# A change to a kernel

A Trainium2 kernel in raw Bass for eight cores. Each change is traced through the code before it is run; then its result is given, and at the end why.

## The inputs

From the reference program:

~~~python
D_MODEL = 1024
BATCH = 1
SEQ = 1024
DEPTH = 1
CONV_CH = D_MODEL
CONV_WIDTH = 31
HEAD_DIM = 128
HEADS_PER_GROUP = 4
ATTN_GROUPS = ((128, 1), (512, 4), (2048, 16))
N_GROUPS = len(ATTN_GROUPS)
N_ATTN_HEADS = HEADS_PER_GROUP * N_GROUPS
ATTN_WIDTH = N_ATTN_HEADS * HEAD_DIM
ATTN_OUT_WIDTH = HEADS_PER_GROUP * HEAD_DIM
BLOCK = 128
D_FF = 2816
EPS = 1e-6
IN_WIDTH = 2 * CONV_CH + 3 * ATTN_WIDTH + 2 * D_MODEL
kernel_name = "hybrid_conformer_dilated_attn_block"
_drawn_inputs = setup_inputs
def setup_inputs(seed: int = 0) -> dict:
    key = jax.random.key(seed)
    ks = jax.random.split(key, 24)
    def w(k, shape, fan_in):
        return jax.random.normal(k, shape, jnp.float32) * (fan_in ** -0.5)
    def gain(k, shape):
        return 1.0 + 0.02 * jax.random.normal(k, shape, jnp.float32)
    def small(k, shape):
        return 0.02 * jax.random.normal(k, shape, jnp.float32)
    Lr = DEPTH
    return {
        "x": jax.random.normal(ks[0], (BATCH, SEQ, D_MODEL), jnp.float32),
        "ffn1_norm": gain(ks[1], (Lr, D_MODEL)),
        "ffn1_w_gate": w(ks[2], (Lr, D_MODEL, D_FF), D_MODEL),
        "ffn1_w_up": w(ks[3], (Lr, D_MODEL, D_FF), D_MODEL),
        "ffn1_w_down": w(ks[4], (Lr, D_FF, D_MODEL), D_FF),
        "mix_norm": gain(ks[5], (Lr, D_MODEL)),
        "w_in": w(ks[6], (Lr, D_MODEL, IN_WIDTH), D_MODEL),
        "conv_dw_kernel": w(ks[7], (Lr, CONV_WIDTH, CONV_CH), CONV_WIDTH),
        "conv_dw_bias": small(ks[8], (Lr, CONV_CH)),
        "conv_ln_gain": gain(ks[9], (Lr, CONV_CH)),
        "conv_ln_bias": small(ks[10], (Lr, CONV_CH)),
        "conv_w_out": w(ks[11], (Lr, CONV_CH, D_MODEL), CONV_CH),
        "attn_w_out": w(ks[12], (Lr, ATTN_OUT_WIDTH, D_MODEL), ATTN_OUT_WIDTH),
        "w_o": w(ks[13], (Lr, D_MODEL, D_MODEL), D_MODEL),
        "ffn2_norm": gain(ks[14], (Lr, D_MODEL)),
        "ffn2_w_gate": w(ks[15], (Lr, D_MODEL, D_FF), D_MODEL),
        "ffn2_w_up": w(ks[16], (Lr, D_MODEL, D_FF), D_MODEL),
        "ffn2_w_down": w(ks[17], (Lr, D_FF, D_MODEL), D_FF),
        "final_norm": gain(ks[18], (D_MODEL,)),
    }
def setup_inputs(seed=0):
    import zlib
    import numpy as np
    out = dict(_drawn_inputs(seed))
    spreads = {}
    factors = {'ffn1_norm': 6.014,
     'mix_norm': 6.257,
     'conv_dw_bias': 34.26,
     'conv_ln_gain': 172.755,
     'conv_ln_bias': 177.68,
     'ffn2_norm': 28.902,
     'final_norm': 24.284}
    for name, (base, spread) in spreads.items():
        noise = np.random.default_rng([zlib.crc32(name.encode()), seed]).standard_normal(out[name].shape)
        drawn = base * np.exp(spread * noise) if base else spread * noise
        out[name] = __import__('jax').numpy.asarray(drawn.astype(out[name].dtype))
    for name, factor in factors.items():
        out[name] = (out[name] * factor).astype(out[name].dtype)
    return out
~~~

## The kernel

This version passes the check below. Parts that the changes do not touch are left out, as marked.

~~~python
from contextlib import ExitStack
import numpy as np
import concourse.bass as bass
from concourse import mybir
F32 = mybir.dt.float32
F32R = mybir.dt.float32r
ALU = mybir.AluOpType
ACT = mybir.ActivationFunctionType
AXX = mybir.AxisListType.X
CORES = 8
P = 128
SEQ = 1024
D_MODEL = 1024
KT = D_MODEL // P
D_FF = 2816
FT = D_FF // P
TAPS = 31
# ... lines 18 to 26 left out
TOKENS = 704
# ... lines 28 to 41 left out
FIRST_TILE = tuple(sum(CHUNKS[:c]) for c in range(len(CHUNKS)))
GRANULE = 512
# ... lines 44 to 49 left out
    for _i in range(_n):
# ... lines 51 to 61 left out
N_LOADS = len(LOADS)
LANDED = []
for _d, (_, _w) in enumerate(LOADS):
    _n = 32 if _w == STAGE else 16
    LANDED.append(_n + (LANDED[_d - 2] if _d >= 2 else 0))
F_OPS = []
for _d, (_g, _w) in enumerate(LOADS):
    _down = [_c for _c in range(len(CHUNKS)) if _d - D_DOWN[_c] in (0, 1)]
    _wide = CHUNKS[_down[0]] * P if _down else GRANULE
    _at = 0 if _w == STAGE else 3
    _first = 0
    while _first < _w:
# ... lines 74 to 76 left out
        F_OPS.append((_d, _at + _first, _g + _first, _n, _wide))
# ... lines 78 to 100 left out
for _n in range(len(FF2) + 1):
    if _n < len(FF2):
        S_UP2.append(_take(KT if FF2[_n] == 512 else KT // 2))
    if _n >= 1:
        S_DOWN2.append(_take(FF2[_n - 1] // P))
N_SLABS = _next
N_DMAS = N_SLABS // 2
SLAB = 1024
# ... lines 109 to 115 left out
for _d in range(N_DMAS):
# ... lines 117 to 120 left out
    _free.append(_slot)
    _before = [_e for _e in range(_d) if SLOT[_e] == _slot]
    SLOT.append(_slot)
    LAST_IN_SLOT.append(_before[-1] if _before else None)
    LOAD_NUMBER.append(len(_before) + 1)
# ... lines 126 to 144 stand in the diff
        BANK_USES.append(BANK_USES[-8])
    B_DOWN.append(len(BANK_USES))
    for _j in range(KT):
        BANK_USES += [("down", KT * _c + _j)] * 2
BANK_FROM = len(BANK_USES) % 8
N_DOWN1 = KT * len(CHUNKS)
# ... lines 151 to 157 stand in the diff
        def sem(name):
            return ctx.enter_context(nc.semaphore(name))
# ... lines 160 to 166 stand in the diff
        slopes = alloc("slopes", [P, N_SLOPES])
        eps = alloc("eps", [P, 1])
        scores_odd = alloc("scores_odd", [P, KEYS])
        rstd = scores_odd[:, 0:TOKENS]
# ... lines 171 to 176 left out
        row_sq = alloc("row_sq", [P, 2, 2])
        row_rstd = alloc("row_rstd", [P, 2])
        with ExitStack() as model:
            h_hi = alloc("h_hi", [P, KT, TOKENS], F32R, model)
# ... lines 181 to 186 stand in the diff
            a_hi = alloc("a_hi", [P, SLOTS, P], F32R, attention)
            a_lo = alloc("a_lo", [P, SLOTS, P], F32R, attention)
            n_hi = alloc("n_hi", [P, KT, P], F32R, attention)
            n_lo = alloc("n_lo", [P, KT, P], F32R, attention)
            late_raw = alloc("late_raw", [P, 2, 2 * SLAB], F32, attention)
            alloc("attention_rest", [P, 2 * KT * TOKENS - KEYS - 2 * D_MODEL - 2 * SLOTS * P - 2 * KT * P - 4 * SLAB], F32,
# ... lines 193 to 197 left out
        with ExitStack() as second:
            last_raw = alloc("last_raw", [P, 3, 2 * SLAB], F32, second)
            alloc("attention_place", [P, 2 * KT * TOKENS - 6 * SLAB], F32, second)
            f2_hi = alloc("f2_hi", [P, FT, P], F32R, second)
            f2_lo = alloc("f2_lo", [P, FT, P], F32R, second)
# ... lines 203 to 208 stand in the diff
            f_lo = alloc("f_lo", [P, max(CHUNKS), TOKENS], F32R, ffn1)
            squares2 = alloc("squares2", [P, 2, TOKENS], F32, ffn1)
            gbuf, hid = squares2[:, 0], squares2[:, 1]
            acc = alloc("acc", [P, TOKENS], F32, ffn1)
            half_sum = acc[:, :].rearrange("p (h t) -> p h t", h=2)
        with ExitStack() as mixer:
            with ExitStack() as convolution:
                z = alloc("z", [P, KT, 2, CONV_EACH], F32, convolution)
            with ExitStack() as squares:
                y_square = alloc("y_square", [P, KT, P], F32, squares)
            alloc("z_place", [P, KT, 2, CONV_EACH], F32, mixer)
            with ExitStack() as gating:
                u_gate = alloc("u_gate", [P, 2, 2 * CONV_EACH], F32, gating)
                u_val = alloc("u_val", [P, 2, 2 * CONV_EACH], F32, gating)
            with ExitStack() as queries:
                q_tok = alloc("q_tok", [P, 2, SLOTS * P], F32, queries)
            scores_even = alloc("scores_even", [P, KEYS], F32, mixer)
            s_buf = (scores_even, scores_odd)
            ln_rstd = alloc("ln_rstd", [P, P], F32, mixer)
            k_t = [alloc(f"k_t{g}", [P, SLOTS, BLOCKS[g] * P], F32, mixer) for g in range(GROUPS)]
            q_t = [alloc(f"q_t{g}", [P, SLOTS, P], F32, mixer) for g in range(GROUPS)]
            own_hi = alloc("own_hi", [P, KT, P], F32R, mixer)
            own_lo = alloc("own_lo", [P, KT, P], F32R, mixer)
        with ExitStack() as last:
            mix_a = alloc("mix_a", [P, D_MODEL], F32, last)
            mix = alloc("mix", [P, D_MODEL], F32, last)
            m_hi = alloc("m_hi", [P, KT, P], F32R, last)
            sq_row = alloc("sq_row", [P, 512], F32, last)
            alloc("ln_place", [P, 2 * KT * 2 * CONV_EACH // 2 + KEYS + P - 3 * D_MODEL - 512], F32, last)
            key_raw = alloc("key_raw", [P, 2, 2 * SLAB], F32, last)
            m_lo = alloc("m_lo", [P, KT, P], F32R, last)
            x2 = alloc("x2", [P, D_MODEL], F32, last)
            h2_hi = alloc("h2_hi", [P, KT, P], F32R, last)
            h2_lo = alloc("h2_lo", [P, KT, P], F32R, last)
            g2 = alloc("g2", [P, 2, 512], F32, last)
        ps = ctx.enter_context(nc.psum_tensor("ps", [P, 8, 512], F32))
        def pair(b):
            return ps[:, b % 8:b % 8 + 2, 0:PART]
# ... lines 247 to 250 left out
        def parts(ap):
            return ap.rearrange("p (h t) -> p h t", h=2)
        def conv_columns(ap):
            return ap[:, NEAR:TOKENS].rearrange("p (s j) -> p s j", s=2)[:, :, CONV_FROM:NEAR_EACH]
# ... lines 255 to 268 left out
        first_landed = [sem(f"first_landed{i}") for i in range(3)]
        taps_loaded, first_added = sem("taps_loaded"), sem("first_added")
        load_landed = [sem(f"load_landed{i}") for i in range(2)]
# ... lines 272 to 275 left out
            sem("w_made"))
        first_act, second_act = sem("first_act"), sem("second_act")
        normed, t1_made, t3_made, t2_made, t4_made = (
# ... lines 279 to 285 stand in the diff
        prep_rounded, prep_ready = sem("prep_rounded"), sem("prep_ready")
        squared, square_added = sem("squared"), sem("square_added")
        mean_ready, rooted, rstd_ready = sem("mean_ready"), sem("rooted"), sem("rstd_ready")
        gate_ready, gate_scaled, gate_act, gate_weighted = (
            sem("gate_ready"), sem("gate_scaled"), sem("gate_act"), sem("gate_weighted"))
        up_ready, hid_made, f_rounded, f_ready = sem("up_ready"), sem("hid_made"), sem("f_rounded"), sem("f_ready")
# ... lines 292 to 322 left out
        def flat(ap):
            return ap.rearrange("p a b -> p (a b)")
        def raw_slot(d):
            n = SLOT[d]
            if n < N_RAW:
                return flat(raw[:, 4 * n:4 * n + 4, :])
# ... lines 329 to 337 left out
        def ring_slab(w, s):
            at = (G_END + 2 * s) % RING
            return flat(w[:, at:at + 2, :])
        def staged(d, first, n, wide=GRANULE):
            at = STAGE * (d % 2) + first
            return raw[:, at:at + n, 0:wide]
        def ringed(w, g, n, wide=GRANULE):
            return w[:, g % RING:g % RING + n, 0:wide]
        def spare(d):
            return flat(staged(d, 0, 3))[:, 0:4 * PART].rearrange("p (k t) -> p k t", k=4)
        first_part, second_part = slice(0, PART), slice(PART, TOKENS)
# ... lines 349 to 359 left out
        row_temp = squares2[:, :, :].rearrange("p a (h t) -> p (a h) t", h=2)
        def form_temp(n):
            if n == FORM_B11:
                return row_temp
            return spare({FORM_T1: 0, FORM_T3: 1, FORM_T2: 0, FORM_B21: 1, FORM_T4: 0, FORM_B22: 1}[n])
        block = ctx.enter_context(nc.Block())
# ... lines 366 to 373 stand in the diff
                if d < len(X_BEFORE):
# ... lines 375 to 381 stand in the diff
                    if d == D_TILE[PLAIN]:
                        sp.wait_ge(form_ready, FORM_T4 + 1)
                    elif d == D_TILE[PLAIN] + 1:
                        sp.wait_ge(form_ready, FORM_B22 + 1)
                    sp.dma_start(flat(staged(d, 1, 1)), w_slabs[d][:, 0:GRANULE]).then_inc(load_landed[d % 2], 16)
                    sp.dma_start(flat(staged(d, 4, 3)), w_slabs[d][:, GRANULE:4 * GRANULE]).then_inc(load_landed[d % 2], 16)
                else:
                    sp.dma_start(flat(staged(d, 3, 4)), w_slabs[d]).then_inc(load_landed[d % 2], 16)
                if d == 4:
                    sp.dma_start(slopes[:, :], slopes_in).then_inc(slopes_loaded, 16)
            for d in range(N_DMAS):
                if d < N_RAW:
                    sp.wait_ge(granule_split, sum(LOADS[min(N_LOADS - 2 + d, N_LOADS - 1)]))
                else:
                    if d == EXTRA_FROM[0]:
                        sp.wait_ge(v_ready, sum(BLOCKS))
                    if d == EXTRA_FROM[1]:
                        sp.wait_ge(scores_ready, SLOTS * GROUPS)
                    if d == EXTRA_FROM[2]:
                        sp.wait_ge(n_ready, 1)
                    if d == EXTRA_FROM[3]:
                        sp.wait_ge(yc_gated, 4)
                        sp.wait_ge(ya_gated, 2)
                    if LAST_IN_SLOT[d] is not None:
                        sp.wait_ge(slab_split, 2 * LAST_IN_SLOT[d] + 2)
                sp.dma_start(raw_slot(d), w_slabs[N_LOADS + d]).then_inc(slab_loaded[SLOT[d]], 16)
                if d == 2 * N_RAW:
                    sp.wait_ge(product_ready, 7 * (FT - PLAIN))
                    sp.dma_start(dist[:, :], dists).then_inc(dist_loaded, 16)
            for h in range(2):
                sp.wait_ge(final_made[h], 1)
                sp.dma_start(out[:, h * 512:(h + 1) * 512], mix[:, h * 512:(h + 1) * 512]).then_inc(out_stored, 16)
            sp.wait_ge(out_stored, 32)
# ... lines 415 to 421 stand in the diff
                    pool.wait_ge(mean_ready, 1)
                    pool.wait_ge(w_made, FT - PLAIN)
                    p.tensor_copy(acc[:, :], squares2[:, i % 2]).then_inc(square_added, 1)
                else:
                    pool.wait_ge(square_added, i)
                    p.tensor_tensor(acc[:, :], acc[:, :], squares2[:, i % 2], ALU.add).then_inc(square_added, 1)
# ... lines 428 to 432 left out
            for i in range(KT):
                pool.wait_ge(u_gated, i + 1)
                pool.wait_ge(u_scaled, 2 * i + 2)
                p.tensor_tensor(z[:, i].rearrange("p s j -> p (s j)"), u_val[:, i % 2], u_gate[:, i % 2],
                                ALU.mult).then_inc(z_made, 1)
            pool.wait_ge(o_ready, SLOTS)
            pool.wait_ge(gates_ready, 4)
            pool.dma_start(gain_row[:, :], final_gain.to_broadcast([P, D_MODEL])).then_inc(gain_loaded, 16)
        @block.tensor
        def _(pe):
# ... lines 443 to 452 left out
            def wait_bank(b):
                if b >= 8:
                    what, n = BANK_USES[b - 8]
                    freed = {"gate": gate_scaled, "up": hid_made, "down": down_added, "mean": rooted, "P6": u2_made,
                             "P1": first_gate, "P7": u3_made, "P5": w_made, "P4": c21_made}[what]
                    pe.wait_ge(freed, n + 1)
            def both_parts(b, g, k, moving, start, stop):
                hi, lo = w_hi[:, g % RING, cols(k)], w_lo[:, g % RING, cols(k)]
                m_hi, m_lo = moving
                dst = [pair(b)[:, h] for h in range(2)]
# ... lines 463 to 471 left out
            def statistics(n, dst):
                pe.wait_ge(const_loaded, 16)
                pe.wait_ge(square_added if n else first_added, KT)
                for h in range(2):
                    end = pe.matmul(dst(h), mean_ones, acc[:, cols(h, PART)], start=True, stop=True)
                return end
            for k in range(KT):
# ... lines 479 to 481 left out
                for part, start in ((w_hi, k == 0), (w_lo, False)):
                    for w in range(2):
                        for h in range(2):
                            pe.matmul(pair(B_TILE[0] + 2 * w)[:, h], part[:, g, cols(2 * w + k % 2)],
                                      h_hi[:, k, cols(h, PART)], start=start, stop=False)
                pe.wait_ge(prep_ready, k + 1)
                for w, done in enumerate((gate_ready, up_ready)):
                    for h in range(2):
                        end = pe.matmul(pair(B_TILE[0] + 2 * w)[:, h], w_hi[:, g, cols(2 * w + k % 2)],
# ... lines 491 to 502 stand in the diff
                        if k % 4 == 0:
                            first.then_inc(granule_used, 4 if g == 4 else 1)
                    end.then_inc(done, 1)
# ... lines 506 to 517 left out
            def seven_products(i):
                g, b, n = G_TILE[i], B_TILE[i], i - PLAIN
# ... lines 520 to 535 left out
            def down_part(c, j, first_f, end_f):
                n, b, g = CHUNKS[c], B_DOWN[c] + 2 * j, G_DOWN[c] + j
                if first_f == 0:
                    wait_bank(b)
                    if BANK_USES[b - 8] != BANK_USES[b - 7]:
# ... lines 541 to 584 left out
            end.then_inc(mean_ready, 1)
# ... lines 586 to 778 left out
            for n, (j, half) in enumerate(WO_ORDER):
# ... lines 780 to 797 left out
                elif j == 2:
                    turn_residual(0)
            def hidden_chunk(n):
# ... lines 801 to 804 left out
                for k in range(KT):
# ... lines 806 to 812 left out
                    elif k == (4 if n == 1 else 0):
# ... lines 814 to 854 left out
                if n + 2 < len(FF2):
                    hidden_chunk(n + 2)
            last_down_chunk(len(FF2) - 1)
# ... lines 858 to 868 stand in the diff
                    d, at, first, n, wide = F_OPS[ops_done[0]]
                    if d == 0 and at < 6:
                        act.wait_ge(first_landed[at - 3], 16)
                    else:
                        act.wait_ge(load_landed[d % 2], LANDED[d])
                    if LOADS[d][1] == STAGE:
                        made = 2 if at < 2 else 1 if at < 4 else 0 if at < 6 else 3
                        if made:
                            act.wait_ge(sums_made, 3 * (D_TILE.index(d) - PLAIN) + made)
                    if first + n > RING:
                        act.wait_ge(granule_used, first + n - RING)
                    a.activation(ringed(w_hi, first, n, wide), staged(d, at, n, wide), ACT.Copy).then_inc(granule_rounded, n)
                    ops_done[0] += 1
            def split_until(n):
                split_to(G_END)
# ... lines 884 to 889 left out
                        act.wait_ge(granule_used, G_END + 2 * s + 2 - RING)
                    a.activation(ring_slab(w_hi, s), raw_slab(s), ACT.Copy).then_inc(slab_rounded, 1)
                    done[0] = s + 1
# ... lines 893 to 908 stand in the diff
            a.activation(parts(rstd[:, :]), pair(B_TILE[0] + 4), ACT.Sqrt, bias=eps[:, :]).then_inc(rooted, 1)
            def round_form(n):
                a.activation(form_hi(n), form_temp(n), ACT.Copy).then_inc(form_rounded, 1)
            def round_hidden1(i):
                act.wait_ge(hid_made, i + 1)
                a.activation(f_hi[:, i - FIRST_TILE[chunk_of(i)]], hid, ACT.Copy).then_inc(f_rounded, 1)
            def chunk_of(i):
                return max(c for c in range(len(CHUNKS)) if FIRST_TILE[c] <= i)
            def second_gate(i):
                act.wait_ge(w_made, i - PLAIN + 1)
                a.activation(gbuf[:, second_part], gbuf[:, second_part], ACT.Silu).then_inc(second_act, 1)
            for i in range(PLAIN):
                split_to(G_TILE[i] + RING)
                act.wait_ge(gate_scaled, i + 1)
                a.activation(gbuf, gbuf, ACT.Silu).then_inc(gate_act, 1)
# ... lines 924 to 926 left out
                split_to(G_TILE[i] + 2 + RING)
# ... lines 928 to 941 left out
            for c, n in enumerate(CHUNKS):
                for i in range(max(PLAIN, FIRST_TILE[c]), FIRST_TILE[c] + n):
                    if i > FIRST_TILE[c]:
                        second_gate(i - 1)
                    split_to(G_TILE[i] + STAGE + 2)
                    if i > FIRST_TILE[c]:
                        round_hidden1(i - 1)
                    split_to(G_TILE[i] + STAGE + 4)
                    act.wait_ge(product_ready, 7 * (i - PLAIN) + 2)
                    act.wait_ge(hid_made, i)
                    a.activation(gbuf[:, first_part], part_bank(B_TILE[i] + 1), ACT.Copy).then_inc(p1_kept, 1)
                    split_to(G_TILE[i] + STAGE + 6)
                    split_to(G_TILE[i] + STAGE + 7)
                    act.wait_ge(first_gate, i - PLAIN + 1)
                    a.activation(gbuf[:, first_part], gbuf[:, first_part], ACT.Silu).then_inc(first_act, 1)
                if c:
                    second_gate(FIRST_TILE[c] + n - 1)
                    split_to(G_DOWN[c] + KT)
                    round_hidden1(FIRST_TILE[c] + n - 1)
                for j in range(KT):
                    split_to(G_DOWN[c] + j + RING)
                    if c == len(CHUNKS) - 1:
                        act.wait_ge(down_added, KT * c + j + 1)
                        square(1, j)
                        split_until((j + 1) // 2 + 1)
            at_slab(S_V[2][1])
            act.wait_ge(mean_ready, 2)
# ... lines 969 to 1058 left out
            a.activation(y_square[:, :, :], y[:, :, :], ACT.Square).then_inc(y_squared, 1)
# ... lines 1060 to 1070 left out
            for i in range(KT):
                a.activation(y[:, i, :], y[:, i, :], ACT.Silu, scale=vec[:, V_LNG + i:V_LNG + i + 1],
                             bias=vec[:, V_LNB + i:V_LNB + i + 1]).then_inc(y_act, 1)
# ... lines 1074 to 1086 left out
            for j in range(4):
                at_slab(S_WO + WO_LAST[j + 1] if j < 3 else S_UP2[0] + 2)
                act.wait_ge(x2_turned, j + 1)
                for k in (2 * j, 2 * j + 1):
                    a.activation(h2_hi[:, k, :], quarter(TURN_BANK[j])[:, k % 2 * P:k % 2 * P + P], ACT.Copy,
                                 scale=vec[:, V_NORM2 + k:V_NORM2 + k + 1]).then_inc(h2_rounded, 1)
            def row_norm(n, made, per_half):
                for h in range(2):
# ... lines 1095 to 1097 left out
                    a.activation(sq_row[:, :], x2[:, h * 512:(h + 1) * 512], ACT.Square,
# ... lines 1099 to 1135 left out
        def _(dve):
# ... lines 1137 to 1139 left out
            def split_to(g):
                while ops_done[0] < len(F_OPS) and F_OPS[ops_done[0]][2] < g:
                    d, at, first, n, wide = F_OPS[ops_done[0]]
                    dve.wait_ge(granule_rounded, first + n)
                    v.tensor_tensor(ringed(w_lo, first, n, wide), staged(d, at, n, wide),
                                    ringed(w_hi, first, n, wide).bitcast(F32), ALU.subtract).then_inc(granule_split, n)
                    ops_done[0] += 1
            def split_until(n):
                split_to(G_END)
# ... lines 1149 to 1155 left out
            def prep(n, d, gain):
                g = vec[:, gain + d:gain + d + 1]
                if n:
                    v.tensor_scalar(h_hi[:, d], x_t[:, d], g, None, ALU.mult).then_inc(prep_rounded, 1)
# ... lines 1160 to 1179 stand in the diff
            dve.wait_ge(rstd_ready, 1)
            def normalise(dst, k0, n, part):
                for k in range(n):
                    v.scalar_tensor_tensor(dst[:, k], x_t[:, k0 + k, part], vec[:, V_NORM1 + k0 + k:V_NORM1 + k0 + k + 1],
                                           rstd[:, part], ALU.mult, ALU.mult).then_inc(normed, 1)
# ... lines 1185 to 1187 left out
            def second_half_forms(k0):
# ... lines 1189 to 1191 left out
                k = slice(k0, k0 + 2)
                dve.wait_ge(normed, 8 + k0 + 2)
                v.tensor_tensor(spare(1)[:, k], spare(1)[:, k], half_sum, ALU.subtract).then_inc(t3_made, 1)
                v.tensor_tensor(spare(0)[:, k], half_sum, spare(0)[:, k], ALU.add).then_inc(t2_made, 1)
# ... lines 1196 to 1203 stand in the diff
                dve.wait_ge(gate_act, i + 1)
                v.tensor_tensor(gbuf, gbuf, rstd[:, :], ALU.mult).then_inc(gate_weighted, 1)
                if i == 1:
                    dve.wait_ge(normed, 8)
                    v.tensor_tensor(spare(0), spare(0), spare(1), ALU.subtract).then_inc(t1_made, 1)
                if i == 2:
                    second_half_forms(0)
                    second_half_forms(2)
                if i == 3:
                    normalise(spare(1), 4, 4, first_part)
# ... lines 1214 to 1220 stand in the diff
                    rest_of_form(FORM_T1)
                if i == 2:
                    rest_of_form(FORM_T3)
# ... lines 1224 to 1228 left out
                v.tensor_tensor(f_lo[:, i], hid, f_hi[:, i].bitcast(F32), ALU.subtract).then_inc(f_ready, 1)
# ... lines 1230 to 1233 left out
            def first_sums(i):
                d = D_TILE[i]
                dve.wait_ge(load_landed[d % 2], LANDED[d])
                at = STAGE * (d % 2)
                v.tensor_tensor(staged(d, 2, 2), raw[:, at + 1:at + 5:3, :],
                                staged(d, 6, 1).broadcast_to([P, 2, GRANULE]), ALU.add).then_inc(sums_made, 1)
            def second_sum(i):
                d = D_TILE[i]
                dve.wait_ge(sums_made, 3 * (i - PLAIN) + 1)
                v.tensor_tensor(staged(d, 0, 1), staged(d, 3, 1), staged(d, 1, 1), ALU.add).then_inc(sums_made, 1)
            def third_sum(i):
                d = D_TILE[i]
                dve.wait_ge(sums_made, 3 * (i - PLAIN) + 2)
                v.tensor_tensor(staged(d, 6, 1), staged(d, 0, 1), staged(d, 5, 1), ALU.add).then_inc(sums_made, 1)
            def second_gate(i):
                n, b = i - PLAIN, B_TILE[i]
                dve.wait_ge(product_ready, 7 * n + 7)
                dve.wait_ge(t5_made, n + 1)
                v.tensor_tensor(gbuf[:, second_part], part_bank(b + 3), gbuf[:, second_part], ALU.add).then_inc(w_made, 1)
            def make_hidden(i):
# ... lines 1254 to 1257 left out
                v.tensor_tensor(hid, hid, gbuf, ALU.mult).then_inc(hid_made, 1)
            def rest_of_hidden1(i, f):
                dve.wait_ge(f_rounded, i + 1)
                v.tensor_tensor(f_lo[:, f], hid, f_hi[:, f].bitcast(F32), ALU.subtract).then_inc(f_ready, 1)
            for c, n in enumerate(CHUNKS):
                for i in range(max(PLAIN, FIRST_TILE[c]), FIRST_TILE[c] + n):
                    g, b, u = G_TILE[i], B_TILE[i], i - PLAIN
# ... lines 1265 to 1267 left out
                    split_to(g + STAGE)
                    if i > FIRST_TILE[c]:
                        make_hidden(i - 1)
                    split_to(g + STAGE + 2)
                    dve.wait_ge(p1_kept, u + 1)
                    v.tensor_tensor(half_sum[:, 0], part_bank(b), gbuf[:, first_part], ALU.subtract).then_inc(u2_made, 1)
                    if i > FIRST_TILE[c]:
                        rest_of_hidden1(i - 1, i - 1 - FIRST_TILE[c])
                    split_to(g + STAGE + 4)
                    dve.wait_ge(product_ready, 7 * u + 3)
                    dve.wait_ge(u2_made, u + 1)
                    v.tensor_tensor(half_sum[:, 1], half_sum[:, 0], part_bank(b + 2), ALU.add).then_inc(u3_made, 1)
                    split_to(g + STAGE + 6)
                    dve.wait_ge(product_ready, 7 * u + 4)
                    dve.wait_ge(u3_made, u + 1)
                    v.tensor_tensor(hid[:, second_part], half_sum[:, 1], part_bank(b + 3), ALU.subtract).then_inc(c22_made, 1)
                    v.tensor_tensor(gbuf[:, second_part], part_bank(b + 3), half_sum[:, 0],
# ... lines 1285 to 1288 left out
                    v.tensor_tensor(hid[:, first_part], half_sum[:, 1], part_bank(b + 4), ALU.add).then_inc(c21_made, 1)
# ... lines 1290 to 1293 left out
                    v.tensor_tensor(gbuf[:, first_part], part_bank(b + 1), gbuf[:, first_part],
                                    ALU.add).then_inc(first_gate, 1)
                last = FIRST_TILE[c] + n - 1
                following = CHUNKS[c + 1] if c + 1 < len(CHUNKS) else 0
                if c:
                    second_gate(last)
                    split_to(G_DOWN[c] + KT)
                    make_hidden(last)
                for j in range(KT):
                    if c and j == 0:
                        if following:
                            first_sums(last + 1)
                        rest_of_hidden1(last, n - 1)
                    if following and j == (0 if c else 3):
                        if not c:
                            first_sums(last + 1)
                        second_sum(last + 1)
                        third_sum(last + 1)
                    if following and j == (4 if c else 5):
                        first_sums(last + 2)
                        second_sum(last + 2)
                        third_sum(last + 2)
                    split_to(G_DOWN[c] + (j + RING if c or j >= 3 else KT))
# ... lines 1317 to 1319 left out
                    v.scalar_tensor_tensor(parts(x_t[:, j]), pair(B_DOWN[c] + 2 * j), 0.5, parts(x_t[:, j]), ALU.mult,
                                           ALU.add).then_inc(down_added, 1)
# ... lines 1322 to 1336 left out
            v.tensor_scalar(half_rstd[:, :], tok_rstd[:, OWN_BLOCK:OWN_BLOCK + 1], 0.5, None, ALU.mult).then_inc(half_made, 1)
            conv_done = [0]
            def conv_steps(count):
                for n in range(conv_done[0], min(conv_done[0] + count, CONV_STEPS)):
                    i = 2 * (n // (2 * TAPS)) + n % 2
# ... lines 1342 to 1348 stand in the diff
                        dve.wait_ge(z_made, i + 2)
                    if n >= 2:
                        dve.wait_ge(conv_step, n - 1)
                    if o == 0:
                        v.tensor_scalar(y[:, i, :], src, k, vec[:, V_DWB + i:V_DWB + i + 1], ALU.mult,
                                        ALU.add).then_inc(conv_step, 1)
                    else:
                        v.scalar_tensor_tensor(y[:, i, :], src, k, y[:, i, :], ALU.mult, ALU.add).then_inc(conv_step, 1)
# ... lines 1357 to 1359 left out
            for i in range(KT):
                at_slab(S_U + 2 * i)
                for w, dst in enumerate((u_gate, u_val)):
# ... lines 1363 to 1367 left out
                    v.tensor_tensor(two(dst[:, i % 2]), two(bank(U_BANK[i % 2][w])[:, 0:2 * CONV_EACH]),
                                    conv_columns(rstd[:, :]), ALU.mult).then_inc(u_scaled, 1)
# ... lines 1370 to 1373 left out
            def keep_keys(g, m):
                (lo, hi), n = SPAN[g], (2 - g) * SLOTS + m
                dve.wait_ge(k_ready, n + 1)
                v.tensor_tensor(k_t[g][:, m, :], bank(4 + K_UNIT + n)[:, 0:hi - lo], rstd[:, lo:hi],
                                ALU.mult).then_inc(k_made, 1)
# ... lines 1379 to 1386 left out
            dve.wait_ge(slopes_loaded, 16)
            dve.wait_ge(dist_loaded, 16)
            def soften(m):
                for g in range(GROUPS):
# ... lines 1391 to 1393 left out
                    v.scalar_tensor_tensor(s_buf[m % 2][:, at], dist[:, at], slopes[:, n:n + 1],
                                           bank(SCORE_BANKS[m][g])[:, 0:BLOCKS[g] * P], ALU.mult,
                                           ALU.add).then_inc(biased, 1)
# ... lines 1397 to 1399 left out
                v.tensor_scalar(neg_max[:, m:m + 1], denom[:, m:m + 1], -SCALE, None, ALU.mult).then_inc(max_negated, 1)
# ... lines 1401 to 1442 left out
            v.tensor_tensor(y[:, :, :], y[:, :, :], over_tiles(ln_rstd[:, :]), ALU.mult).then_inc(y_scaled, 1)
# ... lines 1444 to 1450 left out
            for h in range(2):
# ... lines 1452 to 1454 left out
                v.scalar_tensor_tensor(mix_a[:, at], gates[:, 1, at], 1.0, bank(YA_BANKS[h]), ALU.add,
                                       ALU.mult).then_inc(ya_gated, 1)
# ... lines 1457 to 1460 left out
            for j in range(4):
# ... lines 1462 to 1465 left out
                v.scalar_tensor_tensor(mix[:, at], gates[:, 0, at], 1.0, quarter(YC_BANK[j]), ALU.add,
                                       ALU.mult).then_inc(yc_gated, 1)
                dve.wait_ge(ya_gated, j // 2 + 1)
                dve.wait_ge(yc_gated, j + 1)
                v.tensor_tensor(mix[:, at], mix[:, at], mix_a[:, at], ALU.add).then_inc(mixed, 1)
# ... lines 1471 to 1474 left out
            def rest_of_h2(j):
                dve.wait_ge(h2_rounded, 2 * j + 2)
                for k in (2 * j, 2 * j + 1):
                    v.scalar_tensor_tensor(h2_lo[:, k, :], quarter(TURN_BANK[j])[:, k % 2 * P:k % 2 * P + P],
                                           vec[:, V_NORM2 + k:V_NORM2 + k + 1], h2_hi[:, k, :].bitcast(F32),
                                           ALU.mult, ALU.subtract).then_inc(h2_ready, 1)
            for j in range(5):
                if j < 4:
# ... lines 1483 to 1485 left out
                    v.scalar_tensor_tensor(x2[:, at], quarter(WO_BANK[j]), 0.5, x_own[:, at], ALU.mult,
                                           ALU.add).then_inc(x2_made, 1)
# ... lines 1488 to 1490 left out
            def row_factor(n):
                dve.wait_ge(row_squared, 2 * n + 2)
                v.tensor_tensor(row_sq[:, n, 0:1], row_sq[:, n, 0:1], row_sq[:, n, 1:2], ALU.add).then_inc(row_summed, 1)
# ... lines 1494 to 1498 left out
            def weigh_hidden(n):
# ... lines 1500 to 1503 left out
                v.scalar_tensor_tensor(f2[:, n % 2, 0:FF2[n]], bank(HIDDEN_BANKS[n % 2][1])[:, 0:FF2[n]], row_rstd[:, 0:1],
                                       g2[:, n % 2, 0:FF2[n]], ALU.mult, ALU.mult).then_inc(f2_made, 1)
# ... lines 1506 to 1522 left out
            for h in range(2):
                at = slice(h * 512, (h + 1) * 512)
                dve.wait_ge(down2_ready, h + 1)
                v.scalar_tensor_tensor(x2[:, at], bank(DOWN_BANKS[h]), 0.5, x2[:, at], ALU.mult, ALU.add).then_inc(x3_made, 1)
            dve.wait_ge(gain_loaded, 16)
            for h in range(2):
                at = slice(h * 512, (h + 1) * 512)
                dve.wait_ge(x3_made, h + 1)
                v.tensor_tensor(mix[:, at], x2[:, at], gain_row[:, at], ALU.mult).then_inc(gained, 1)
# ... lines 1532 to 1534 left out
            v.tensor_scalar(mix[:, 512:1024], mix[:, 512:1024], row_rstd[:, 1:2], None, ALU.mult).then_inc(final_made[1], 1)
def _shape_constants():
    consts = np.zeros((P, N_CONST), np.float32)
# ... lines 1538 to 1550 left out
def _distances(core):
    tokens = _column_tokens(core)
    query = tokens[OWN:OWN + P, None]
    cols = []
    for g, (lo, hi) in enumerate(SPAN):
        key = tokens[None, lo:hi]
        back = query - key
        steps = back // DILATION[g]
        valid = (key >= 0) & (back >= 0) & (back % DILATION[g] == 0) & (steps <= P)
        cols.append(np.where(valid, steps, MASKED))
    return np.concatenate(cols, axis=1).astype(np.float32)
def _columns(w, first):
    return w[:, first:first + P].reshape(KT, P, P).transpose(1, 0, 2).reshape(P, SLAB)
def _loads(t):
    gate, up, down = (t[n][0] for n in ("ffn1_w_gate", "ffn1_w_up", "ffn1_w_down"))
    for c, n in enumerate(CHUNKS):
# ... lines 1567 to 1578 left out
        yield padded[:, 0:4].reshape(P, 2 * SLAB)
        yield padded[:, 4:8].reshape(P, 2 * SLAB)
def _slabs(t):
# ... lines 1582 to 1585 left out
    def pairs_of_rows(first):
        rows = w_in[:, first:first + 512].reshape(4, 2, P, 512)
        for j in range(4):
            yield rows[j].transpose(1, 0, 2).reshape(P, SLAB)
# ... lines 1590 to 1611 left out
    rows = t["conv_w_out"][0].reshape(2, 4, P, 4, 256)
    for j in range(4):
        for half in range(2):
            yield rows[half, :, :, j].transpose(1, 0, 2).reshape(P, SLAB)
    rows = t["w_o"][0].reshape(2, 4, P, 4, 256)
    for j, half in WO_ORDER:
        yield rows[half, :, :, j].transpose(1, 0, 2).reshape(P, SLAB)
    gate, up, down = (t[n][0] for n in ("ffn2_w_gate", "ffn2_w_up", "ffn2_w_down"))
    for n in range(len(FF2) + 1):
        if n < len(FF2):
            first, wide = 512 * n, FF2[n]
            both = np.stack([w[:, first:first + wide].reshape(KT, P, wide) for w in (gate, up)], axis=2)
            per = SLAB // (2 * wide)
            both = both.reshape(KT // per, per, P, 2 * wide)
            for s in range(KT // per):
                yield both[s].transpose(1, 0, 2).reshape(P, SLAB)
# ... lines 1628 to 1631 left out
def kernel(**inputs):
    import concourse.bacc as _bacc
    from concourse.bass_utils import run_bass_kernel_spmd as _run
    t = {name: np.asarray(a) for name, a in inputs.items()}
    w_slabs = np.zeros((N_LOADS + N_DMAS, P, 2 * SLAB), np.float32)
    for d, load in enumerate(_loads(t)):
        w_slabs[d] = load
    for s, slab in enumerate(_slabs(t)):
        w_slabs[N_LOADS + s // 2, :, s % 2 * SLAB:(s % 2 + 1) * SLAB] = slab
    feature_cols = [t[n].reshape(KT, P).T for n in
                    ("ffn1_norm", "mix_norm", "ffn2_norm", "conv_ln_gain", "conv_ln_bias", "conv_dw_bias")]
    taps = t["conv_dw_kernel"][0].reshape(TAPS, KT, P).transpose(2, 1, 0).reshape(P, KT * TAPS)
# ... lines 1644 to 1650 stand in the diff
    }
    in_maps = []
    for core in range(CORES):
        x_cols = np.zeros((D_MODEL, TOKENS), np.float32)
# ... lines 1655 to 1663 stand in the diff
    r = _run(nc, in_maps, core_ids=list(range(CORES)))
    result = np.empty((1, SEQ, D_MODEL), np.float32)
    for core in range(CORES):
        first = WINDOW * (core // 2) + core % 2
        result[0, first:first + WINDOW:2] = r.results[core]["out_rows"]
    return result
~~~

## The check

Each version is built for the chip and then run in the instruction-level simulator with its race detector on. The run must end, and the outputs must be finite and agree with the reference within bounds. A version can fail by a data race, a semaphore race, a deadlock, NaN or inf, wrong values, a read of memory that it has not written, or a refusal by the build. The simulator fills memory that was never written with NaN and refuses most reads of bytes that still belong to an earlier tile.

## Change 1, to the kernel above

~~~diff
--- before.py
+++ after.py
@@ -126,19 +126,24 @@
 N_SLOTS = N_RAW + sum(len(_slots) for _slots in EXTRA_SLOTS)
 X_BEFORE = (0, 4, 6, 7)
 V_NORM1, V_MIX, V_NORM2, V_LNG, V_LNB, V_DWB = range(0, 48, 8)
-V_TAPS = 48
-N_VEC = V_TAPS + KT * TAPS
+N_VEC = 48
 C_IDENT, C_MEAN = 0, P
 N_CONST = 2 * P
 N_SLOPES = SLOTS * GROUPS
-BANK_USES, B_TILE, B_DOWN = [], [], []
+BANK_USES, B_TILE, B_UP, B_DOWN = [], [], [], []
 for _c, _n in enumerate(CHUNKS):
     for _i in range(FIRST_TILE[_c], FIRST_TILE[_c] + _n):
         B_TILE.append(len(BANK_USES))
         if _i < PLAIN:
-            BANK_USES += [("gate", _i)] * 2 + [("up", _i)] * 2
+            BANK_USES += [("gate", _i)] * 2
+            if _i == 1:
+                BANK_USES += BANK_USES[-8:-4]
+            B_UP.append(len(BANK_USES))
+            BANK_USES += [("up", _i)] * 2
             if _i == 0:
                 BANK_USES += [("mean", 0)] * 2
+            elif _i == 1:
+                BANK_USES += BANK_USES[-8:-6]
         else:
             BANK_USES += [(_what, _i - PLAIN) for _what in ("P6", "P1", "P7", "P5", "P4")]
     if len(BANK_USES) % 2:
@@ -151,7 +156,7 @@
 FORM_T1, FORM_T3, FORM_T2, FORM_B21, FORM_T4, FORM_B11, FORM_B22 = range(7)
 UNITS = [("q", 1), ("q", 2), ("q_t", 1), ("q", 3), ("q_t", 2), ("q_t", 3)] + [("k", _n + 1) for _n in range(SLOTS * GROUPS)]
 Q_UNIT, Q_T_UNIT, K_UNIT = (0, 1, 3), (2, 4, 5), 6
-def build_block(nc, x_in, w_slabs, vecs, consts, slopes_in, dists, final_gain, out):
+def build_block(nc, first_in, x_in, w_slabs, taps_in, consts, slopes_in, dists, final_gain, out):
     with ExitStack() as ctx:
         def alloc(name, shape, dt=F32, scope=ctx):
             return scope.enter_context(nc.sbuf_tensor(name, shape, dt))
@@ -160,7 +165,7 @@
         raw = alloc("raw", [P, 2 * STAGE, GRANULE])
         w_hi = alloc("w_hi", [P, RING, GRANULE], F32R)
         w_lo = alloc("w_lo", [P, RING, GRANULE], F32R)
-        vec = alloc("vec", [P, N_VEC])
+        taps = alloc("taps", [P, KT * TAPS])
         const = alloc("const", [P, N_CONST])
         ident = const[:, C_IDENT:C_IDENT + P]
         mean_ones = const[:, C_MEAN:C_MEAN + P]
@@ -181,6 +186,9 @@
             h_lo = alloc("h_lo", [P, KT, TOKENS], F32R, model)
             t_hi = alloc("t_hi", [P, 3, 4, PART], F32R, model)
             t_lo = alloc("t_lo", [P, 3, 4, PART], F32R, model)
+        with ExitStack() as opening:
+            alloc("h_first", [P, 2 * KT * TOKENS], F32, opening)
+            squares1 = alloc("squares1", [P, KT, TOKENS], F32, opening)
         with ExitStack() as attention:
             p_t = alloc("p_t", [P, KEYS], F32, attention)
             gates = alloc("gates", [P, 2, D_MODEL], F32, attention)
@@ -203,6 +211,9 @@
             alloc("x_own_place", [P, sum(BLOCKS) * SLOTS * P + D_MODEL - 2 * FT * P], F32, second)
             later_raw = alloc("later_raw", [P, 2 * SLAB], F32, second)
         alloc("h_place", [P, 2 * KT * TOKENS + 24 * PART])
+        with ExitStack() as loading:
+            first_load = alloc("first_load", [P, N_VEC + TOKENS], F32, loading)
+        vec = alloc("vec", [P, N_VEC])
         with ExitStack() as ffn1:
             x_t = alloc("x_t", [P, KT, TOKENS], F32, ffn1)
             f_hi = alloc("f_hi", [P, max(CHUNKS), TOKENS], F32R, ffn1)
@@ -279,7 +290,7 @@
             sem("normed"), sem("t1_made"), sem("t3_made"), sem("t2_made"), sem("t4_made"))
         form_rounded, form_ready = sem("form_rounded"), sem("form_ready")
         slab_rounded, slab_split, slab_used = sem("slab_rounded"), sem("slab_split"), sem("slab_used")
-        vec_loaded, const_loaded, slopes_loaded = sem("vec_loaded"), sem("const_loaded"), sem("slopes_loaded")
+        const_loaded, slopes_loaded = sem("const_loaded"), sem("slopes_loaded")
         dist_loaded, gain_loaded = sem("dist_loaded"), sem("gain_loaded")
         eps_made, table_loaded = sem("eps_made"), sem("table_loaded")
         x_loaded = [sem(f"x_loaded{d}") for d in range(KT)]
@@ -366,8 +377,9 @@
         @block.sync
         def _(sp):
             for i in range(4):
-                sp.dma_start(flat(staged(0, 3 + i, 1)), w_slabs[0][:, i * GRANULE:(i + 1) * GRANULE]).then_inc(
-                    first_landed[i] if i < 3 else load_landed[0], 16)
+                if i < 2:
+                    sp.dma_start(flat(staged(0, 3 + i, 1)), w_slabs[0][:, i * GRANULE:(i + 1) * GRANULE]).then_inc(
+                        first_landed[i], 16)
                 d = 2 * i + 1
                 sp.dma_start(x_t[:, d], x_in[d]).then_inc(x_loaded[d], 16)
             for d in range(1, N_LOADS):
@@ -375,7 +387,7 @@
                     sp.wait_ge(x_loaded[X_BEFORE[d]], 16)
                 if d == 2:
                     sp.dma_start(const[:, :], consts).then_inc(const_loaded, 16)
-                    sp.dma_start(vec[:, V_TAPS:N_VEC], vecs[:, V_TAPS:N_VEC]).then_inc(taps_loaded, 16)
+                    sp.dma_start(taps[:, :], taps_in).then_inc(taps_loaded, 16)
                 if d >= 2:
                     sp.wait_ge(granule_split, sum(LOADS[d - 2]))
                 if LOADS[d][1] == STAGE:
@@ -415,7 +427,6 @@
         @block.gpsimd
         def _(pool):
             p = nc.gpsimd
-            pool.dma_start(vec[:, 0:V_TAPS], vecs[:, 0:V_TAPS]).then_inc(vec_loaded, 16)
             for i in range(KT):
                 pool.wait_ge(squared, KT + i + 1)
                 if i == 0:
@@ -491,12 +502,13 @@
                                         h_lo[:, k, cols(h, PART)], start=False, stop=k == KT - 1)
                     if k == KT - 1:
                         end.then_inc(done, 1)
-            statistics(0, lambda h: pair(B_TILE[0] + 4)[:, h]).then_inc(mean_ready, 1)
             def plain_tile(i):
                 for w, done in enumerate((gate_ready, up_ready)):
-                    b = B_TILE[i] + 2 * w
+                    b = B_UP[i] if w else B_TILE[i]
                     wait_bank(b)
                     for k in range(KT):
+                        if i == 1 and w == 0 and k == 2:
+                            statistics(0, lambda h: pair(B_TILE[0] + 4)[:, h]).then_inc(mean_ready, 1)
                         g = G_TILE[i] + 2 * w + k // 4
                         pe.wait_ge(granule_split, g + 1)
                         first, end = both_parts(b, g, k % 4, (h_hi[:, k], h_lo[:, k]), k == 0, k == KT - 1)
@@ -858,11 +870,15 @@
         @block.scalar
         def _(act):
             a = nc.scalar
-            act.dma_start(x_t[:, 0], x_in[0]).then_inc(x_loaded[0], 16)
+            act.dma_start(first_load[:, :], first_in).then_inc(x_loaded[0], 16)
             act.wait_ge(eps_made, 1)
             a.activation(row_rstd[:, 0:1], eps[:, :], ACT.Copy).then_inc(table_loaded, 1)
             for d in range(2, KT, 2):
                 act.dma_start(x_t[:, d], x_in[d]).then_inc(x_loaded[d], 16)
+                if d < KT - 2:
+                    i = d // 2 + 1
+                    act.dma_start(flat(staged(0, 3 + i, 1)), w_slabs[0][:, i * GRANULE:(i + 1) * GRANULE]).then_inc(
+                        first_landed[i] if i < 3 else load_landed[0], 16)
             done, ops_done = [0], [0]
             def split_to(g):
                 while ops_done[0] < len(F_OPS) and F_OPS[ops_done[0]][2] < g:
@@ -893,16 +909,24 @@
             def at_slab(s):
                 split_until(s + N_W)
             def square(n, i):
-                if i >= 2:
-                    act.wait_ge(square_added if n else first_added, i - 1)
-                a.activation(squares2[:, i % 2], x_t[:, i], ACT.Square).then_inc(squared, 1)
+                if n and i >= 2:
+                    act.wait_ge(square_added, i - 1)
+                a.activation(squares2[:, i % 2] if n else squares1[:, i], x_t[:, i], ACT.Square).then_inc(squared, 1)
             split_to(1)
-            act.wait_ge(vec_loaded, 16)
             for d in range(KT):
+                if d in (2, 6):
+                    split_to(2 if d == 2 else 4)
                 act.wait_ge(x_loaded[d], 16)
                 a.activation(h_hi[:, d], x_t[:, d], ACT.Copy,
                              scale=vec[:, V_NORM1 + d:V_NORM1 + d + 1]).then_inc(prep_rounded, 1)
-                split_to(min(d + 2, 4))
+                if d == 2:
+                    square(0, 0)
+                    square(0, 1)
+                elif d == 3:
+                    split_to(3)
+                    square(0, 2)
+                    square(0, 3)
+            for d in range(4, KT):
                 square(0, d)
             split_to(RING)
             act.wait_ge(mean_ready, 1)
@@ -1160,20 +1184,29 @@
                 dve.wait_ge(prep_rounded, KT * n + d + 1)
                 v.scalar_tensor_tensor(h_lo[:, d], x_t[:, d], g, h_hi[:, d].bitcast(F32), ALU.mult,
                                        ALU.subtract).then_inc(prep_ready, 1)
+            def add_square(d):
+                dve.wait_ge(squared, d + 1)
+                if d == 1:
+                    v.tensor_tensor(acc[:, :], squares1[:, 0], squares1[:, 1], ALU.add).then_inc(first_added, 2)
+                else:
+                    dve.wait_ge(first_added, d)
+                    v.tensor_tensor(acc[:, :], acc[:, :], squares1[:, d], ALU.add).then_inc(first_added, 1)
             split_to(1)
             for d in range(KT):
+                if d in (2, 6):
+                    split_to(2 if d == 2 else 4)
                 dve.wait_ge(x_loaded[d], 16)
-                if d == 0:
-                    dve.wait_ge(vec_loaded, 16)
                 prep(0, d, V_NORM1)
-                split_to(min(d + 2, 4))
-                if d == 1:
-                    dve.wait_ge(squared, 2)
-                    v.tensor_tensor(acc[:, :], squares2[:, 0], squares2[:, 1], ALU.add).then_inc(first_added, 2)
-                elif d:
-                    dve.wait_ge(squared, d + 1)
-                    dve.wait_ge(first_added, d)
-                    v.tensor_tensor(acc[:, :], acc[:, :], squares2[:, d % 2], ALU.add).then_inc(first_added, 1)
+                if d == 2:
+                    add_square(1)
+                elif d == 3:
+                    split_to(3)
+                    add_square(2)
+                    add_square(3)
+            for d in (4, 5, 6):
+                add_square(d)
+            split_to(6)
+            add_square(7)
             split_to(RING)
             dve.wait_ge(rooted, 1)
             v.reciprocal(rstd[:, :], rstd[:, :]).then_inc(rstd_ready, 1)
@@ -1196,8 +1229,6 @@
             for i in range(PLAIN):
                 split_to(G_TILE[i] + RING)
                 dve.wait_ge(gate_ready, i + 1)
-                if i == 0:
-                    dve.wait_ge(first_added, KT)
                 v.tensor_tensor(parts(gbuf), pair(B_TILE[i]), parts(rstd[:, :]), ALU.mult).then_inc(gate_scaled, 1)
                 if i == 1:
                     normalise(spare(1), 0, 4, second_part)
@@ -1214,7 +1245,7 @@
                 split_to(G_TILE[i] + 2 + RING)
                 dve.wait_ge(up_ready, i + 1)
                 dve.wait_ge(gate_weighted, i + 1)
-                v.tensor_tensor(parts(hid), pair(B_TILE[i] + 2), parts(gbuf), ALU.mult).then_inc(hid_made, 1)
+                v.tensor_tensor(parts(hid), pair(B_UP[i]), parts(gbuf), ALU.mult).then_inc(hid_made, 1)
                 if i == 0:
                     normalise(spare(0), 0, 4, first_part)
                 if i == 1:
@@ -1342,7 +1373,7 @@
                     o = n % (2 * TAPS) // 2
                     at = (TAPS + 1) // 2 - o // 2
                     src = z[:, i, o % 2, at:at + P]
-                    k = vec[:, V_TAPS + i * TAPS + TAPS - 1 - o:V_TAPS + i * TAPS + TAPS - o]
+                    k = taps[:, i * TAPS + TAPS - 1 - o:i * TAPS + TAPS - o]
                     if n == 0:
                         dve.wait_ge(taps_loaded, 16)
                     if n % (2 * TAPS) == 0:
@@ -1644,7 +1675,7 @@
     consts, slope_cols = _shape_constants()
     shared = {
         "w_slabs": w_slabs,
-        "vecs": np.ascontiguousarray(np.concatenate(feature_cols + [taps], axis=1)),
+        "taps_in": np.ascontiguousarray(taps),
         "consts": consts,
         "slopes_in": slope_cols,
         "final_gain": np.ascontiguousarray(t["final_norm"].reshape(1, D_MODEL)),
@@ -1655,9 +1686,10 @@
         for col, token in enumerate(_column_tokens(core)):
             if token >= 0:
                 x_cols[:, col] = t["x"][0, token]
-        in_maps.append({"x_in": x_cols.reshape(KT, P, TOKENS), "dists": _distances(core), **shared})
+        x_cols = x_cols.reshape(KT, P, TOKENS)
+        in_maps.append({"first_in": np.concatenate(feature_cols + [x_cols[0]], axis=1), "x_in": x_cols, "dists": _distances(core), **shared})
     nc = _bacc.Bacc("TRN2", target_bir_lowering=False, num_devices=CORES)
-    names = ("x_in", "w_slabs", "vecs", "consts", "slopes_in", "dists", "final_gain")
+    names = ("first_in", "x_in", "w_slabs", "taps_in", "consts", "slopes_in", "dists", "final_gain")
     args = [nc.dram_tensor(n, in_maps[0][n].shape, F32, kind="ExternalInput").ap() for n in names]
     out = nc.dram_tensor("out_rows", (P, D_MODEL), F32, kind="ExternalOutput").ap()
     build_block(nc, *args, out)
~~~

### Trace

1. Hunks in order.
- Bank table: `V_TAPS` goes and `N_VEC` is 48. A `B_UP` list is added, and tile 1 gets padding entries in `BANK_USES`.
- Signature: `first_in` and `taps_in` replace `vecs`.
- Allocations: `taps` [P, 248] stands where `vec` stood. `squares1` lies over the model region. `first_load` [P, 752] is opened and closed, then `vec` [P, 48] and `x_t` follow.
- Semaphores: `vec_loaded` goes.
- SP: granules 0 and 1 of load 0 stay there, and `taps` gets its own DMA. Pool loses the `vec` DMA.
- PE: `statistics(0)` moves into tile 1, gate, k == 2, and the up bank comes from `B_UP`.
- ACT: `first_load` DMA, granules 2 and 3, new order of splits and squares.
- DVE: `add_square`, new order, the `first_added` wait before gate 0 removed, hid reads `pair(B_UP[i])`, taps slice changed.
- Host: packing of `first_in` and `taps_in`.

2. Bank table by hand. Tile 0: gate at 0,1; `B_UP[0]` = 2, up at 2,3; mean at 4,5. Tile 1: `B_TILE[1]` = 6, gate at 6,7. The length is 8, so `BANK_USES[-8:-4]` copies entries 0..3 to 8..11. `B_UP[1]` = 12, up at 12,13, which are banks 4,5. The length is 14, so `BANK_USES[-8:-6]` copies entries 6,7 to 14,15. Tile 2: gate 16, up 18. Tile 3: gate 20, up 22.

3. Does each reuse wait for the true last reader?
- Up 1 (12) reads entry 4, "mean", so it waits `rooted` >= 1. The square root is the reader of `pair(4)`.
- Gate 2 (16) reads entry 8, gate 0: `gate_scaled` >= 1.
- Up 2 (18) reads entry 10, up 0: `hid_made` >= 1.
- Gate 3 (20) reads entry 12, up 1: `hid_made` >= 2, and hid 1 reads `pair(12)`, banks 4,5.
- Up 3 (22) reads entry 14, gate 1: `gate_scaled` >= 2.

All are matched. From tile 2 on the sequence is moved by 6, an even number, so `pair` still starts on even banks. Later waits use distance 8 and not absolute numbers. A down pair with mixed entries is covered by `if BANK_USES[b - 8] != BANK_USES[b - 7]`. `BANK_FROM` moves too; its uses are in left-out lines, so nothing is claimed there beyond its being derived from the table.

4. Does `statistics` inside an open gate group damage it? Gate 1 accumulates in banks 6,7 and the mean matmuls write 4,5. The Trainium skill's PSUM page limits the clearing by a first matmul to its own bank and quadrants, so the partial sums of gate 1 keep their bits. Nothing has used 4,5 earlier.

5. Could the moved mean deadlock? PE needs `granule_split` >= 5 for tile 1's first granule, then `first_added` >= 8. DVE runs `split_to(6)`, `add_square(7)`, `split_to(RING)` and only then waits `rooted`. ACT finishes all eight squares, does `split_to(RING)`, then waits `mean_ready`. Neither needs the mean before granules 4 and 5 are split. PE then finishes gate 1 and waits `rooted` for up 1; ACT needs nothing further from PE to issue it. SP brings `const` at d == 2 before its wait on `granule_split`. No cycle closes. ACT's next ring reuse, after tile 0's gate, is met by `granule_used` += 4 at g == 4, already issued in gate 1.

6. ACT against DVE at the start. ACT: op 0; prep 0,1; op 1; prep 2; squares 0,1; prep 3; op 2; squares 2,3; prep 4,5; op 3; prep 6,7; squares 4..7. DVE: split 0; prep 0,1; split 1; prep 2; `add_square(1)` waiting `squared` >= 2; prep 3; split 2; adds 2,3 waiting `squared` 3 and 4; prep 4,5; split 3; prep 6,7; adds 4..6; splits to 6; add 7. Each DVE wait on ACT is met by an ACT item that does not wait on DVE. `first_added` goes 2,3,...,8; add 2 waits 2, add 7 waits 7, so each in-place update of `acc` is after the one before. PE wants 8. These assume one granule per op for load 0, which the per-granule `first_landed` waits imply.

7. Where does `squares1` lie? Its offset is 2·8·704 = 11264 elements and its length 5632, so it ends at 16896. `h_place` has 11264 + 24·352 = 19712. It fits, and of the model region it lies over `t_hi` and `t_lo` only. Are these written while squares are still read? The forms come from `normalise`, after `rstd_ready`, itself after `rooted`, `mean_ready` and `first_added` >= 8. So all readings end first, and ACT too has waited `mean_ready`.

8. The removed DVE wait `first_added, KT` guarded `gbuf` against the squares in `squares2`. The first pass no longer writes `squares2`, so nothing is left to guard. In the second pass `square` keeps `square_added`, with i - 1 as before. The `squared` total is still KT in pass one, as Pool's `KT + i + 1` expects.

9. Is `vec` written, although no DMA names it? `first_load` starts where `vec` then starts, since its scope closes before `vec` is allocated. `vec` takes 48·4 = 192 bytes, a multiple of 64, so `x_t` starts at column 48 of `first_load` unless padding is coarser than that. Columns 48..751 are exactly `x_t[:, 0]`. The host concatenates six [P, 8] blocks in the order V_NORM1..V_DWB, then `x_cols[0]` [P, 704]: [P, 752] on both sides. The one completion is `x_loaded[0]` += 16; ACT and DVE both wait it at d = 0 before reading either. The overlap is by address, and `x_t`'s other seven tiles have their own loads.

10. Are granules 2 and 3 properly signalled? ACT's loop gives d = 2 → i = 2, `first_landed[2]`; d = 4 → i = 3, `load_landed[0]`; d = 6 is excluded. All four granules are loaded once. Two queues now increment `load_landed[0]`. SP's d == 2 increment comes after `granule_split` >= 4, which follows ACT's wait of `load_landed[0]` >= 16. So that wait can be met only by granule 3's DMA. SP's `x_loaded[4]` and `x_loaded[6]` come from ACT DMAs issued without any wait except `eps_made`.

11. Taps: KT·TAPS = 248 columns; the slice `i*TAPS + TAPS-1-o` keeps its offset less 48. `taps_loaded` is waited at n == 0. Total space is unchanged: 296 columns before, 248 + 48 after. Operands of the new adds are fp32 SBUF, all at partition 0.

12. Weighing: no unordered access, wrong bank or closed wait cycle was found. The riskiest new access is the reading of `vec` and `x_t[:, 0]` through bytes written as `first_load`; it is closed by `act.wait_ge(x_loaded[d], 16)` with its DVE twin, and by the adjacency of the allocations. The residue is allocator padding and the unseen users of `BANK_FROM`. The forecast is a pass.

Verdict before the run: it passes the check (chance of passing: 85 in 100).

### Result

The version read memory that it had not written, or went out of bounds.

~~~text
RuntimeError: Attempt to read data for sbuf tensor x_t (id: 49) accessed memory that's potentially conflicting with
  - first_load (line 162, 
~~~

## Trying a fix

The message says that a read through `x_t` (id 49) met bytes that conflict with `first_load`; it is cut inside its reference to line 162. Step 9 rested on equal addresses: `first_load` is `N_VEC + TOKENS` = 752 columns, `vec` takes the first 48, and `x_t[:, 0]` the other 704. ACT's one DMA writes all 752 as `first_load`, nothing writes `x_t[:, 0]`, and `prep` and ACT's `h_hi` line read it by that name. `x_loaded[0]` gives order, but the bytes still belong to the earlier tensor. The same slip stands for `vec`. The repair must make writer and readers use one tensor. Making `vec` and `x_t` slices of a widened `first_load` mends both and keeps the single DMA; places must still reserve the space, since `vec` outlives `ffn1`.

~~~diff
--- before.py
+++ after.py
@@ -213,8 +213,10 @@
         alloc("h_place", [P, 2 * KT * TOKENS + 24 * PART])
         with ExitStack() as loading:
-            first_load = alloc("first_load", [P, N_VEC + TOKENS], F32, loading)
-        vec = alloc("vec", [P, N_VEC])
+            first_load = alloc("first_load", [P, N_VEC + KT * TOKENS], F32, loading)
+        vec = first_load[:, 0:N_VEC]
+        x_t = first_load[:, N_VEC:N_VEC + KT * TOKENS].rearrange("p (k t) -> p k t", k=KT)
+        alloc("vec_place", [P, N_VEC])
         with ExitStack() as ffn1:
-            x_t = alloc("x_t", [P, KT, TOKENS], F32, ffn1)
+            alloc("x_place", [P, KT * TOKENS], F32, ffn1)
             f_hi = alloc("f_hi", [P, max(CHUNKS), TOKENS], F32R, ffn1)
             f_lo = alloc("f_lo", [P, max(CHUNKS), TOKENS], F32R, ffn1)
@@ -871,5 +873,5 @@
         def _(act):
             a = nc.scalar
-            act.dma_start(first_load[:, :], first_in).then_inc(x_loaded[0], 16)
+            act.dma_start(first_load[:, 0:N_VEC + TOKENS], first_in).then_inc(x_loaded[0], 16)
             act.wait_ge(eps_made, 1)
             a.activation(row_rstd[:, 0:1], eps[:, :], ACT.Copy).then_inc(table_loaded, 1)
~~~

Writes and reads of `vec` and `x_t` now name one tensor. It holds 48 + 5632 = 5680 columns, the same that `vec_place` and `x_place` reserve, so the space total stays. Mixer tensors later overwrite only the `x_t` columns. The risks are that ownership is kept per tensor and not per byte, that a left-out line needs `x_t` as a handle and not a slice, and a second fault in the new bank order. A pass is likely. Chance of passing: 84 in 100.

The patched version passed the check.

The run confirms that the refusal came from names: with `vec` and `x_t` as slices of the written `first_load`, the check passes; the patched version was not run on a chip. The patch removes the refusal, adds no order and gives up no part of the change. If the allocator packs without padding, it leaves every address and every instruction as they were, so it only quiets the check. "nothing writes `x_t[:, 0]`" holds only up to the prep: the line that increments `down_added` writes `x_t[:, j]` for j = 0 later.

## Why change 1 failed

The deciding rule is the check's own: the simulator refuses most reads of bytes that still belong to an earlier tile. A semaphore wait does not change whose bytes they are. Before the change, ACT's DMA wrote `x_t[:, 0]` under its own name, and DMAs on Pool and SP wrote `vec` under its own; `x_loaded[0]` and `vec_loaded` then ordered the first reads.

On a chip, bytes go by address. If the allocator packs 48·4 = 192 bytes without padding, columns 48 to 751 are exactly `x_t[:, 0]` and the wait on `x_loaded[0]` orders them, so likely only the checker objects. That packing is not run; the repair makes it certain.

The trace in hindsight. Step 9 went wrong. It asked whether `vec` is written "although no DMA names it", worked out the columns correctly, and then closed with "The overlap is by address". That assumed that the simulator judges bytes by address alone, and left unchecked the printed rule about bytes of an earlier tile. Asking who writes `x_t[:, 0]` under that name before the prep reads it would have shown the failure before the run: nobody.

Step 12 named this same access as the riskiest and closed it with `act.wait_ge(x_loaded[d], 16)`, which orders time and says nothing of ownership. Its residue, allocator padding and the unseen users of `BANK_FROM`, was not what decided the run.

Step 7's overlay differs: the squares are written and read as `squares1`, and the forms that come to lie over them are written under their own names before they are read. The patched version keeps it. The recounts of banks in steps 2 and 3, of `first_added` in step 6 and of the 296 columns in step 11 hold.

To carry over. When data is written through one tensor whose place other tensors share, check that every read of that data uses the tensor that was written or a view of it. For most reads, a tensor laid over it later must first be written under its own name on the bytes that it reads. A semaphore wait and matching addresses do not satisfy this simulator.
